# A change to a kernel

A Trainium2 kernel in raw Bass. Each change is traced through the code before it is run; then its result is given, and at the end why.

## The inputs

From the reference program:

~~~python
D_MODEL = 1024
BATCH = 1
SEQ = 256
DEPTH = 2
CHUNK = 64
D_MIX = D_MODEL
GM_WIDTH = D_MIX // 2
GM_HEADS = 8
GM_HEAD_DIM = GM_WIDTH // GM_HEADS
GM_BLOCK = 128
SB_WIDTH = D_MIX - GM_WIDTH
SB_HEADS = 8
SB_HEAD_DIM = SB_WIDTH // SB_HEADS
SB_BLOCK = 128
IN_COLS = 2 * GM_WIDTH + 3 * SB_WIDTH
PEER_HEADS = 8
PEER_QUERY_DIM = 256
PEER_HALF = PEER_QUERY_DIM // 2
N_KEYS = 128
N_EXPERTS = N_KEYS * N_KEYS
PEER_TOPK = 16
PEER_BLOCK = 128
ADA_SCALE = 0.5
EPS = 1e-6
N_EVEN = (DEPTH + 1) // 2
N_ODD = DEPTH // 2
D_FF = 2816
FFN_RES = 0.5
NORM_EPS = 1e-6
POOL_WINDOWS = (2, 4, 8, 16)
N_POOL_GROUPS = 4
POOL_WIDTH = D_MODEL // 2
POOL_GROUP = POOL_WIDTH // N_POOL_GROUPS
CONV_WIDTH = D_MODEL // 2
CONV_KERNEL = 31
AB_IN = POOL_WIDTH + 2 * CONV_WIDTH
AB_OUT = POOL_WIDTH + CONV_WIDTH
N_HEADS = 16
HEAD_DIM = 64
ATTN_WIDTH = N_HEADS * HEAD_DIM
N_IDX_HEADS = 8
IDX_DIM = 64
TOPK_MAX = 256
Q_BLOCK = 128
C_IN = sum(C_SPLITS)
REL_BUCKETS = 32
REL_MAX_DIST = 128
def setup_inputs(seed=0):
    out = dict(first_inputs(seed))
    for name, value in second_inputs(seed + 1).items():
        if name != "x":
            out[name + "_2"] = value
    for name, value in third_inputs(seed + 2).items():
        if name != "x":
            out[name + "_3"] = value
    return out
def setup_inputs(seed=0):
    import zlib
    import numpy as np
    out = dict(_drawn_inputs(seed))
    spreads = {}
    factors = {'d_skip_3': 2.758}
    for name, (base, spread) in spreads.items():
        noise = np.random.default_rng([zlib.crc32(name.encode()), seed]).standard_normal(out[name].shape)
        drawn = base * np.exp(spread * noise) if base else spread * noise
        out[name] = __import__('jax').numpy.asarray(drawn.astype(out[name].dtype))
    for name, factor in factors.items():
        out[name] = (out[name] * factor).astype(out[name].dtype)
    return out
~~~

## The kernel

This version passes the check below. Parts that the changes do not touch are left out, as marked.

~~~python
from collections import namedtuple
from contextlib import ExitStack, contextmanager
import math
import numpy as np
import concourse.bass as bass
from concourse import mybir
ALU = mybir.AluOpType
ACT = mybir.ActivationFunctionType
AX = mybir.AxisListType
F32 = mybir.dt.float32
F32R = mybir.dt.float32r
I32 = mybir.dt.int32
U32 = mybir.dt.uint32
P = 128
D = 1024
KT = D // P
SEQ = 256
NB = SEQ // P
HALF = D // 2
RING = 6
SLOT = 2048
BANK = 512
# ... lines 23 to 25 left out
EPS = 1e-6
# ... lines 27 to 29 left out
HEADS = 8
TOPK = 16
SIDE_RING = 6
SIDE_COLS = 1024
SIDE_GROUP = 2
SPLIT = 4
PAIR = 2
URING = 10
VRING = 10
# ... lines 39 to 52 left out
    before = i[:, None] < i[None, :]
# ... lines 54 to 93 left out
class Program:
    def __init__(self, nc, a):
        self.nc, self.a = nc, a
        self.ctx = ExitStack()
        self.n_stage = 0
    def sb(self, name, shape, dt=F32, ctx=None):
        if ctx is not None:
            name = f"{name}_{self.n_stage}"
        return (ctx or self.ctx).enter_context(self.nc.sbuf_tensor(name, shape, dt))
    def place(self):
        nc = self.nc
        consts, where = shape_constants()
        self.X = self.sb("X", [P, NB, D])
        self.hT = self.sb("hT", [P, KT, SEQ])
# ... lines 108 to 112 left out
        self.ident = table("ident")
        self.anti = table("anti")
        self.upto = table("upto")
        self.after = table("after")
        self.from_ = table("from_")
        self.ones = table("ones")
# ... lines 119 to 122 left out
        self.neghalf = table("neghalf")
# ... lines 124 to 130 left out
        self.xn = self.sb("xn", [P, NB, D])
        self.cact = self.sb("cact", [P, KT])
        self.first_mod = self.sb("first_mod", [P, 2 * KT])
        self.mod = self.sb("mod", [P, 48])
        self.modA = self.sb("modA", [P, 2, KT])
        self.gate = self.sb("gate", [P, 2, D])
        self.PS = self.ctx.enter_context(nc.psum_tensor("PS", [P, 8, BANK], F32))
        self.banks = [[nc.alloc_semaphore(f"stage{b}_{i}") for i in range(24)] for b in range(2)]
        self.w_landed = [nc.alloc_semaphore(f"w_landed{i}") for i in range(RING)]
        self.w_used = nc.alloc_semaphore("w_used")
# ... lines 141 to 143 left out
        self.v_landed = [nc.alloc_semaphore(f"v_landed{i}") for i in range(VRING)]
# ... lines 145 to 148 left out
    def col(self, name, j=0):
        for g, rows in enumerate(PARAM_GROUPS):
            at = 0
            for n, count in rows:
                if n == name:
                    return self.prm[:, g, at + j:at + count]
                at += count
        raise KeyError(name)
# ... lines 157 to 214 left out
    def load_weights(self, sp, name, side=None, hold=None, ahead=RING):
# ... lines 216 to 218 left out
        side_first, first = self.side_issued, self.issued
        for n in range(first, last):
            due = side_last if name == "ahead" else side_first + -(-(side_last - side_first) * 3 * (n - first + 1) // (2 * (last - first)))
            self.load_side(sp, min(due, side_last))
            if hold and n == end:
                sp.wait_ge(*hold)
            if n >= RING:
                sp.wait_ge(self.w_used, n - RING + 1)
            slot = self.ring[:, n % RING, :]
            kind, what = self.chunks[n]
            if kind == "lin":
                for at, w, width, src in what:
                    dst = slot[:, 0:4 * width].rearrange("p (k n) -> p k n", k=4)[:, :, at:at + w]
                    sp.dma_start(dst, src).then_inc(self.w_landed[n % RING], 16)
            else:
                dst = slot.rearrange("p (k n) -> p k n", k=2)
                sp.dma_start(dst, what).then_inc(self.w_landed[n % RING], 16)
# ... lines 236 to 241 left out
    def load_side(self, sp, upto):
        for n in range(self.side_issued, upto):
            if n >= SIDE_RING:
                sp.wait_ge(self.side_used, n - SIDE_RING + 1)
# ... lines 246 to 262 left out
    def sum_columns(self, out, v):
        for k in range(KT):
            ins = self.nc.tensor.matmul(out[:, k:k + 1], self.side_acc[:, v, k * P:(k + 1) * P], self.ones[:, 0:1],
                                        start=True, stop=True, skip_group_check=True)
        return ins
    def sum_spread(self, bank, v):
        for h in range(2):
            ins = self.nc.tensor.matmul(self.PS[:, bank + h, :], self.ones, self.side_acc[:, v, h * BANK:(h + 1) * BANK],
                                        start=True, stop=True)
        return ins
    def place_side(self, ctx, count):
        self.side_ring = self.sb("ada_ring", [P, SIDE_RING, SIDE_COLS], ctx=ctx)
        self.side_acc = self.sb("ada_sums", [P, 6, D], ctx=ctx)
        self.side_end += count
    def take(self, pe):
        n = self.taken
        self.taken += 1
# ... lines 280 to 286 stand in the diff
        self.base = self.taken
        names = names.split()
        assert len(names) <= len(mine)
        with nc.Block(no_gpsimd_drain=True) as block:
            @block.gpsimd
            def _(pool):
                nc.gpsimd.sem_clear(range(other[0].num, other[-1].num + 1))
# ... lines 294 to 300 stand in the diff
        for b in range(NB):
            nc.vector.tensor_tensor_reduce(self.xn[:, b, :], self.X[:, b, :], self.X[:, b, :], 1.0 / D, EPS,
                                           ALU.mult, ALU.add, self.ms[:, b:b + 1])
        nc.vector.drain().then_inc(S.n_ms, 1)
        if between:
            between()
        ve.wait_ge(S.n_rstd, 1)
        for b in range(NB):
            nc.vector.tensor_scalar(self.xn[:, b, :], self.X[:, b, :], self.rstd[:, b:b + 1], None,
                                    ALU.mult).then_inc(S.n_xn, 1)
        self.evacuate_tiles(ve, nc.vector, S, 1, scale, shift)
    def norm_gpsimd(self, pool, S):
        pool.wait_ge(S.n_ms, 1)
        self.nc.gpsimd.tensor_tensor(self.rstd[:], self.ms[:], self.neghalf[:, 0:NB], ALU.pow).then_inc(S.n_rstd, 1)
# ... lines 315 to 323 stand in the diff
                for j in range(4):
                    k = 4 * g + j
# ... lines 326 to 332 stand in the diff
                eng.wait_ge(S.n_tr, 2 * b + g + 1)
                for j in range(4):
                    k = 4 * g + j
                    out = self.hT[:, k, b * P:(b + 1) * P]
                    src = self.PS[:, 4 + 2 * b + g, j * P:(j + 1) * P]
                    bias = shift[:, k:k + 1] if shift is not None else 0.0
                    if odd:
                        if shift is None:
                            ins = ops.tensor_scalar(out, src, scale[:, k:k + 1], None, ALU.mult)
                        else:
                            ins = ops.tensor_scalar(out, src, scale[:, k:k + 1], bias, ALU.mult, ALU.add)
                    elif shift is None:
                        ins = ops.activation(out, src, ACT.Copy, scale=scale[:, k:k + 1])
                    else:
                        ins = ops.activation(out, src, ACT.Identity, bias=bias, scale=scale[:, k:k + 1])
                ins.then_inc(first if first is not None and b == 0 else S.n_hT, 1)
# ... lines 349 to 351 left out
    def project(self, pe, S, jobs, actT, kts, first=0):
        nc = self.nc
        for j, (kind, w) in enumerate(jobs, first):
            pair = 2 * (j % 2)
            if j >= 2:
                pe.wait_ge((S.p_free0, S.p_free1)[j % 2], 2 * (j // 2))
            for g in range(kts // 4):
                slot = self.take(pe)[:, 0:4 * w].rearrange("p (k n) -> p k n", k=4)
                for kk in range(4):
                    k = 4 * g + kk
                    if kind == "T":
                        for b in range(NB):
                            ins = nc.tensor.matmul(self.PS[:, pair + b, 0:w], actT[:, k, b * P:(b + 1) * P],
                                                   slot[:, kk, :], start=(k == 0), stop=(k == kts - 1),
                                                   skip_group_check=True)
# ... lines 367 to 374 left out
        self.half_slots, self.ahead, self.plain = slots, 0, ()
# ... lines 376 to 381 left out
    def weights_hi(self, act, S, first, last):
        for n in range(self.base + first, self.base + last):
            i = n % self.half_slots
            act.wait_ge(self.w_landed[n % RING], self.landed_at[n])
# ... lines 386 to 388 left out
            self.nc.scalar.copy(self.w_hi_ring[:, i, :], self.ring[:, n % RING, :]).then_inc(S.w_hi, 1)
# ... lines 390 to 395 left out
    def tokens_hi(self, act, S, hh):
        act.drain()
        for g in range(2):
            if g == 1:
                act.wait_ge(S.n_hT, self.N_HT)
            self.nc.scalar.copy(hh[:, 4 * g:4 * g + 4, 0, :], self.hT[:, 4 * g:4 * g + 4, :]).then_inc(S.h_hi, 1)
# ... lines 402 to 407 left out
    def project_halves(self, pe, S, jobs, tok_hi, tok_lo, kts, first=0, ready=None):
        nc = self.nc
        for j, kind in enumerate(jobs, first):
            pair = 2 * (j % 2)
            if j >= 2:
                pe.wait_ge((S.p_free0, S.p_free1)[j % 2], 2 * (j // 2))
            for g in range(kts // 4):
# ... lines 415 to 422 left out
                for kk in range(4):
                    k = 4 * g + kk
                    st, sp = k == 0, k == kts - 1
# ... lines 426 to 431 left out
                    else:
                        for t in range(4):
                            out, col = self.PS[:, pair + t // 2, (t % 2) * SEQ:(t % 2 + 1) * SEQ], slice(t * P, (t + 1) * P)
# ... lines 435 to 440 left out
    def bank(self, j, e):
# ... lines 442 to 444 left out
    def load_constants(self):
        nc, a = self.nc, self.a
        with ExitStack() as ctx, self.stage("rows turned turned_out") as (block, S):
# ... lines 448 to 451 left out
            for g, group in enumerate(PARAM_GROUPS):
                at = 0
                for name, count in group:
                    src = a[name]
# ... lines 456 to 459 left out
            def _(sp):
                sp.wait_ge(loads, 16 * len(dmas))
                self.load_side(sp, SIDE_RING)
            @block.vector
            def _(ve):
                nc.vector.memset(rows[:], 0.0).then_inc(S.rows, 1)
                ve.wait_ge(S.turned, 1)
                for g in range(len(PARAM_GROUPS)):
                    ins = nc.vector.tensor_copy(self.prm[:, g, :], self.PS[:, g, 0:P])
                ins.then_inc(S.turned_out, 1)
            @block.scalar
            def _(act):
                act.wait_ge(S.rows, 1)
                for dst, src in dmas:
                    act.dma_start(dst, src).then_inc(loads, 16)
                act.wait_ge(loads, 16 * len(dmas))
            @block.tensor
            def _(pe):
                pe.wait_ge(loads, 16 * len(dmas))
                for g in range(len(PARAM_GROUPS)):
                    ins = nc.tensor.transpose(self.PS[:, g, 0:P], rows[:, g, :], self.ident)
                ins.then_inc(S.turned, 1)
    def ada_start(self):
        nc = self.nc
        group = KT * SIDE_GROUP
        with self.stage("silu summed columns", "ahead", side=group) as (block, S):
            @block.scalar
            def _(act):
                nc.scalar.activation(self.cact[:], self.col("c"), ACT.Silu).then_inc(S.silu, 1)
                act.wait_ge(S.columns, 1)
                nc.scalar.copy(self.first_mod[:], self.PS[:, 0, 0:2 * KT])
            @block.vector
            def _(ve):
                ve.wait_ge(S.silu, 1)
                self.sum_side(ve, group)
                nc.vector.drain().then_inc(S.summed, 1)
            @block.tensor
            def _(pe):
                pe.wait_ge(S.summed, 1)
                self.sum_columns(self.PS[:, 0, 0:KT], 0)
                self.sum_columns(self.PS[:, 0, KT:2 * KT], 1).then_inc(S.columns, 1)
                self.keep_clock(1, 14)
    def ffn(self, name, gain=None, layer_norm=None, after=4, gain_next=None):
        nc = self.nc
        with ExitStack() as ctx, self.stage(
# ... lines 505 to 524 left out
            def product(out, left, right, start, stop, terms=((0, 0), (0, 1), (1, 0))):
                for a_, b_ in terms:
                    ins = nc.tensor.matmul(out, left[a_], right[b_], start=start and a_ + b_ == 0, stop=stop and a_ == 1,
                                           skip_group_check=True)
                return ins
            def halves(c):
# ... lines 531 to 761 left out
            def _(pool):
                if layer_norm:
                    self.layer_norm_gpsimd(pool, S)
                else:
                    self.norm_gpsimd(pool, S)
    def copy_tiles(self, eng, copy, S, odd):
        for b in range(NB):
            eng.wait_ge(S.n_tr, 2 * b + odd + 1)
            copy(self.hT[:, 4 * odd:4 * odd + 4, b * P:(b + 1) * P],
                 self.PS[:, 4 + 2 * b + odd, :].rearrange("p (k n) -> p k n", k=4)).then_inc(S.n_hT, 1)
    def layer_norm_scalar(self, act, S):
        for b in range(NB):
            act.wait_ge(S.l_mu, b + 1)
            self.nc.scalar.activation(self.hT[:, 4 * b:4 * b + 4, :].rearrange("p k n -> p (k n)"), self.X[:, b, :], ACT.Square,
                                      bias=self.negmu[:, b:b + 1], accum_out=self.ms[:, b:b + 1])
            self.nc.scalar.drain().then_inc(S.l_ms, 1)
    def layer_norm_gpsimd(self, pool, S):
        nc = self.nc
        for b in range(NB):
            pool.wait_ge(S.l_var, b + 1)
            nc.gpsimd.tensor_tensor(self.rstd[:, b:b + 1], self.mu[:, b:b + 1], self.neghalf[:, b:b + 1], ALU.pow).then_inc(S.l_rstd, 1)
    def layer_norm_center(self, lnp, b):
        self.nc.vector.scalar_tensor_tensor(self.xn[:, b, :], self.X[:, b, :], self.negmu[:, b:b + 1], lnp[:, 0, :], ALU.add, ALU.mult)
    def layer_norm_variance(self, ve, S, b):
        ve.wait_ge(S.l_ms, b + 1)
        self.nc.vector.tensor_scalar(self.mu[:, b:b + 1], self.ms[:, b:b + 1], 1.0 / D, LN_EPS, ALU.mult, ALU.add).then_inc(S.l_var, 1)
# ... lines 788 to 790 left out
    def load_final_gain(self, act, gain):
        act.dma_start(self.gate[:, 0, :], gain.partition_broadcast(P)).then_inc(self.gain_landed, 16)
        self.gains += 1
    def final_norm(self, lead):
        nc = self.nc
        with self.stage("ms rstd done") as (block, S):
            g = self.gate[:, 0, :]
            @block.tensor
            def _(pe):
                self.keep_clock(0, lead)
# ... lines 801 to 812 left out
            def _(pool):
                pool.wait_ge(S.ms, 1)
                nc.gpsimd.tensor_tensor(self.rstd[:], self.ms[:], self.neghalf[:, 0:NB], ALU.pow).then_inc(S.rstd, 1)
    def store(self, out):
        nc = self.nc
        stored = nc.alloc_semaphore("stored")
        with self.stage("") as (block, S):
            @block.scalar
            def _(act):
                act.dma_start(out[0].rearrange("(b p) d -> p b d", p=P), self.X[:]).then_inc(stored, 16)
                act.wait_ge(stored, 16)
    def mixer(self, l):
        nc, a = self.nc, self.a
        with ExitStack() as ctx:
            U = self.sb("gelu_u", [P, NB, HALF], ctx=ctx)
            V = self.sb("gelu_v", [P, NB, HALF], ctx=ctx)
            QT = self.sb("stick_qT", [P, 4, SEQ], ctx=ctx)
            KT_ = self.sb("stick_kT", [P, 4, SEQ], ctx=ctx)
            SV = self.sb("stick_v", [P, NB, HALF], ctx=ctx)
# ... lines 832 to 841 stand in the diff
                    self.norm_tensor(pe, S)
                    pe.wait_ge(S.n_hT, self.N_HT)
                    self.project(pe, S, jobs, self.hT, KT)
                    self.keep_clock(4, 6)
                @block.scalar
                def _(act):
                    act.dma_start(vgain[:], a["gm_vnorm"][l].partition_broadcast(P)).then_inc(side, 16)
                    act.dma_start(ws[:], a["gm_ws"][l].rearrange("h t s -> t h s")).then_inc(side, 16)
                    for i, v in enumerate((2, 5)):
                        act.dma_start(self.gate[:, i, :], a["ada_b"][l, v * D:(v + 1) * D].partition_broadcast(P)).then_inc(side, 16)
                    self.norm_scalar(act, S, self.modA[:, 0, :], self.mod[:, 0:KT])
                    for j, dst in enumerate((U, V)):
# ... lines 854 to 859 stand in the diff
                @block.vector
                def _(ve):
                    nc.vector.tensor_tensor(self.mod[:, 0:2 * KT], self.first_mod[:], bias[:, 0:2 * KT], ALU.add)
                    nc.vector.drain()
                    nc.vector.scalar_tensor_tensor(self.modA[:, 0, :], self.mod[:, KT:2 * KT], 1.0,
                                                   self.col("norm_mix")[:, KT * l:KT * (l + 1)], ALU.add, ALU.mult)
                    self.norm_vector(ve, S, self.modA[:, 0, :], self.mod[:, 0:KT])
                    left = 2 * group
                    for j, dst, scale in ((2, QT, 0.125), (3, KT_, 1.0)):
                        count = left * 5 // 8 if j == 2 else left // 2
                        self.sum_side(ve, count)
                        left -= count
                        self.leave(ve, j)
# ... lines 873 to 888 stand in the diff
                ab = self.sb("stick_abs", [P, AHEAD, W3], ctx=inner)
                sp = self.sb("stick_softplus", [P, AHEAD, W3], ctx=inner)
# ... lines 891 to 913 stand in the diff
                        pe.wait_ge(S.att, h + 1)
                        A = at[:, h % 2, :]
# ... lines 916 to 952 stand in the diff
                    def log_keep(h):
                        i = h % AHEAD
                        act.wait_ge(S.scores, h + 1)
                        nc.scalar.activation(ab[:, i, :], self.PS[:, z_banks[i], 0:W3], ACT.Abs)
                        nc.scalar.drain()
                        nc.scalar.activation(sp[:, i, :], ab[:, i, :], ACT.Exp, scale=-1.0)
                        nc.scalar.drain()
                        nc.scalar.activation(sp[:, i, :], sp[:, i, :], ACT.Ln, bias=1.0).then_inc(S.sp, 1)
                    def weights(h):
                        act.wait_ge(S.expo, h + 1)
# ... lines 963 to 975 stand in the diff
                        i = h % AHEAD
                        ve.wait_ge(S.sp, h + 1)
                        nc.vector.scalar_tensor_tensor(sp[:, i, :], self.PS[:, z_banks[i], 0:W3], 0.0, sp[:, i, :], ALU.max, ALU.add)
                        nc.vector.drain()
                        nc.vector.scalar_tensor_tensor(keep[:, i, :], sp[:, i, :], -1.0, self.strict3, ALU.mult,
                                                       ALU.mult).then_inc(S.keep, 1)
                    def exponents(h):
                        ve.wait_ge(S.summed, h + 1)
                        if h >= 2:
# ... lines 985 to 1055 stand in the diff
                        self.sum_columns(self.PS[:, 4, KT:2 * KT], 1).then_inc(S.columns, 1)
                    self.keep_clock(6, 5)
                @block.scalar
                def _(act):
                    act.wait_ge(S.n_xn, 1)
                    self.norm_scalar(act, S, gains[:], None)
                    if l == 0:
                        act.wait_ge(S.columns, 1)
                        nc.scalar.copy(self.first_mod[:], self.PS[:, 4, 0:2 * KT])
                @block.vector
# ... lines 1066 to 1081 stand in the diff
                    self.gated_residual(ve, S, 0, ctx)
                @block.gpsimd
                def _(pool):
                    pool.wait_ge(S.n_ms, 1)
                    nc.gpsimd.tensor_tensor(rs4[:], ms4[:], self.neghalf[:, 0:4], ALU.pow).then_inc(S.n_rstd, 1)
    def gated_residual(self, ve, S, which, ctx):
        nc = self.nc
        for j in range(2):
            c = slice(j * BANK, (j + 1) * BANK)
            self.leave(ve, j)
            for b in range(NB):
                nc.vector.tensor_tensor(self.xn[:, b, c], self.bank(j, b), self.gate[:, which, c],
                                        ALU.mult).then_inc(self.freed(S, j), 1)
# ... lines 1095 to 1103 left out
    def peer(self, l):
        nc, a = self.nc, self.a
        with ExitStack() as ctx:
# ... lines 1107 to 1112 left out
            side = nc.alloc_semaphore(f"peer_side{l}")
            LISTS = 2 * PAIR
# ... lines 1115 to 1128 left out
            shifted = self.sb("gate_shifted", [P, PAIR, TOPK], ctx=ctx)
# ... lines 1130 to 1139 left out
            def columns(p):
# ... lines 1141 to 1144 left out
            summed = [n for n in range(slots) if n not in tail]
# ... lines 1146 to 1172 left out
            def pairs(ve, S, p):
# ... lines 1174 to 1179 left out
                nc.vector.tensor_tensor(shifted[:, r], ts[:, r], ts[:, r, 0:1].to_broadcast([P, heads, TOPK]),
                                        ALU.subtract).then_inc(S.shifted, 1)
# ... lines 1182 to 1204 left out
            def gates(ve, S, p):
# ... lines 1206 to 1220 left out
            with self.stage(
                    "n_ms n_rstd n_xn n_tr n_hT0 n_hT p_free0 p_free1 back keysT keysT_out half scores score_out "
                    "queries shifted expd ids dots gelu weights diag tail", f"peer_q{l}",
                    hold=slot_landed(self.v_landed, VRING, (l + 1) * slots - 4)) as (block, S):
                QT = self.sb("peer_qT", [P, 2, LISTS, SEQ], ctx=ctx)
# ... lines 1226 to 1239 left out
                def _(pe):
                    def scores(j, first, last, blocks=range(NB)):
                        for b in blocks:
                            for i in range(first, last):
                                ins = nc.tensor.matmul(self.PS[:, 4 + b, i * P:(i + 1) * P],
                                                       QT[:, j % 2, i, b * P:(b + 1) * P], keysT[:, i % 2, :],
                                                       start=True, stop=True)
                            ins.then_inc(S.scores, 1)
# ... lines 1248 to 1257 left out
                    def half(e, lo, hi):
                        for k in range(KT):
                            for t in range(2):
                                c = (2 * e + t) * P
                                ins = nc.tensor.matmul(self.PS[:, e, t * SEQ + lo:t * SEQ + hi], wq[k // 4][:, k % 4, c:c + P],
                                                       self.hT[:, k, lo:hi], start=(k == 0 and t == 0 and lo == 0), stop=(k == KT - 1),
                                                       skip_group_check=True)
# ... lines 1265 to 1476 left out
    def pool_conv(self):
        nc, a = self.nc, self.a
        PAD = KERN - 1
        with ExitStack() as ctx:
# ... lines 1481 to 1488 left out
            side = nc.alloc_semaphore("pool_w_landed")
# ... lines 1490 to 1495 left out
                def _(pe):
                    self.norm_tensor(pe, S, lead=23, pause=11)
                    self.project_halves(pe, S, ["F"] * 3, hh[:, :, 0, :], hh[:, :, 1, :], KT, ready=S.h_lo)
                    self.keep_clock(7, 9)
# ... lines 1500 to 1527 left out
                def _(pool):
                    self.norm_gpsimd(pool, S)
            with self.stage("diag conv_pe pool_in pool_mm pool_out mean_mm centred var_mm c_var c_rstd c_diag c_spread zn conv_out sq w_hi w_lo y_pool y_hi y_conv") as (block, S):
# ... lines 1531 to 1538 left out
                sq = sig
                taps = self.col("conv_w_2").rearrange("p (j c) -> p j c", c=4)
                bias = self.col("conv_b_2")
# ... lines 1542 to 1651 left out
                def _(pool):
                    pool.wait_ge(S.c_var, 1)
                    nc.gpsimd.tensor_tensor(self.rstd[:], self.ms[:], self.neghalf[:, 0:NB], ALU.pow).then_inc(S.c_rstd, 1)
            self.output_projection("ab_out", YT_hi, YT_lo, 2)
    def output_projection(self, name, YT_hi, YT_lo, ahead):
        self.ahead = ahead
        with self.stage("p_free0 p_free1 w_hi w_lo", name) as (block, S):
            @block.tensor
            def _(pe):
                self.project_halves(pe, S, ["T"] * 2, YT_hi, YT_lo, KT)
            @block.scalar
            def _(act):
                self.weights_hi(act, S, self.ahead, 4)
            @block.vector
            def _(ve):
                self.weights_lo(ve, S, self.ahead, 4)
                self.plain_residual(ve, S)
    def attention(self, block, S, ctx, heads, dh, QT, KT_, V, mask, bias, YT_hi, YT_lo):
        nc = self.nc
        W3 = 3 * P
        AHEAD = 4
# ... lines 1673 to 1682 left out
        def _(pe):
            def scores(h):
# ... lines 1685 to 1693 left out
            def turn(h):
# ... lines 1695 to 1697 left out
                T, p = self.PS[:, 2 + h % 2, :], lg[:, h % AHEAD, :]
# ... lines 1699 to 1701 left out
            def values(h):
# ... lines 1703 to 1707 left out
                nc.tensor.matmul(O[:, P:SEQ], V[:, 1, c], pT[:, h % 2, SEQ:W3], start=False, stop=True,
                                 skip_group_check=True).then_inc(S.a_val, 1)
# ... lines 1710 to 1781 left out
    def sparse_attention(self):
        nc, a = self.nc, self.a
        W3 = 3 * P
        AH = 16
        with ExitStack() as ctx:
            QT = self.sb("dsa_qT", [P, KT, SEQ], ctx=ctx)
            KT_ = self.sb("dsa_kT", [P, KT, SEQ], ctx=ctx)
# ... lines 1789 to 1934 left out
                def _(pool):
                    self.norm_gpsimd(pool, S)
# ... lines 1937 to 1941 left out
                def _(pe):
                    pe.wait_ge(side, 48)
# ... lines 1944 to 2126 left out
                def _(pool):
                    for n, (c, g) in enumerate(work):
                        if n >= 2:
                            pool.wait_ge(S.seg, n - 1)
                        for r in range(SSM_R // 2):
                            h = SSM_R * g + r
                            ins = nc.gpsimd.tensor_scalar(lhs[:, n % 2, r, :], self.after, DA[:, c, h:h + 1], None, ALU.mult)
                        ins.then_inc(S.lhs, 1)
# ... lines 2135 to 2237 left out
    def mamba_output(self, ctx, XS, YS, QT, KT_, V, hh):
# ... lines 2239 to 2241 left out
        with ExitStack() as inner, self.stage("p_free0 p_free1 w_hi w_lo z z_used g_ms g_rstd g_y turned scaled out_hi out_lo", "ssm_z") as (block, S):
# ... lines 2243 to 2249 left out
            ZJOBS, QJOBS, KJOBS, AHEAD = 4, 2, 2, 2
# ... lines 2251 to 2344 left out
            def _(pool):
                pool.wait_ge(S.g_ms, 1)
                nc.gpsimd.tensor_tensor(grs[:], gms[:], self.neghalf[:, 0:NB * SSM_G], ALU.pow).then_inc(S.g_rstd, 1)
        self.ahead = 2
        with self.stage("p_free0 p_free1 w_hi w_lo", "ssm_out") as (block, S):
            @block.tensor
            def _(pe):
                self.project_halves(pe, S, ["T"] * 2, YT_hi, YT_lo, 16)
            @block.scalar
            def _(act):
                self.weights_hi(act, S, self.ahead, 6)
                for j in range(2):
                    self.weights_hi(act, S, 6 + 3 * j, 9 + j)
                    self.leave(act, j, per=4)
                    for e in range(2):
                        nc.scalar.copy(YS[:, e, j * BANK:(j + 1) * BANK], self.bank(j, e)).then_inc(self.freed(S, j), 1)
            @block.vector
            def _(ve):
                self.weights_lo(ve, S, self.ahead, 10)
# ... lines 2364 to 2370 left out
        side = nc.alloc_semaphore("moba_side")
# ... lines 2372 to 2374 left out
        self.ahead = 2
# ... lines 2376 to 2381 left out
            def _(pe):
                self.project_halves(pe, S, ["T"] * 4, hh[:, :, 0, :], hh[:, :, 1, :], KT)
                self.project_halves(pe, S, ["T"] * 2, YT_hi, YT_lo, KT, first=4)
                self.keep_clock(7, 9)
# ... lines 2386 to 2421 left out
        self.ahead = 1
# ... lines 2423 to 2436 left out
            def _(act):
                for i in range(4):
                    g, b = i // 2, i % 2
                    act.wait_ge(S.n_tr, i + 1)
                    nc.scalar.copy(hh[:, 4 * g:4 * g + 4, 0, b * P:(b + 1) * P],
                                   self.PS[:, 4 + 2 * b + g, :].rearrange("p (k n) -> p k n", k=4)).then_inc(S.h_hi, 1)
                self.weights_hi(act, S, self.ahead, 4)
                self.layer_norm_scalar(act, S)
# ... lines 2445 to 2475 left out
            def _(pool):
                self.layer_norm_gpsimd(pool, S)
# ... lines 2478 to 2519 left out
~~~

## The check

Each version is built for the chip and then run in the instruction-level simulator with its race detector on. The run must end, and the outputs must be finite and agree with the reference within bounds. A version can fail by a data race, a semaphore race, a deadlock, NaN or inf, wrong values, a read of memory that it has not written, or a refusal by the build. The simulator fills memory that was never written with NaN and refuses most reads of bytes that still belong to an earlier tile.

## Change 1, to the kernel above

~~~diff
--- before.py
+++ after.py
@@ -280,7 +280,7 @@
         pe.wait_ge(self.w_landed[n % RING], self.landed_at[n])
         return self.ring[:, n % RING, :]
     @contextmanager
-    def stage(self, names, weights=None, side=None, hold=None):
+    def stage(self, names, weights=None, side=None, hold=None, ahead=RING):
         nc = self.nc
         mine, other = self.banks[self.n_stage % 2], self.banks[(self.n_stage + 1) % 2]
         self.n_stage += 1
@@ -294,7 +294,7 @@
             if weights or side is not None:
                 @block.sync
                 def _(sp):
-                    self.load_weights(sp, weights, side, hold, 2 if hold else RING)
+                    self.load_weights(sp, weights, side, hold, 2 if hold else ahead)
             yield block, namedtuple("StageSemaphores", names)(*mine[:len(names)])
     def norm_vector(self, ve, S, scale, shift, between=None):
         nc = self.nc
@@ -315,9 +315,9 @@
     def keep_clock(self, bank, count):
         for _ in range(count):
             self.nc.tensor.matmul(self.PS[:, bank, 0:P], self.ones, self.ident, start=True, stop=True, skip_group_check=True)
-    def norm_tensor(self, pe, S, src=None, lead=17, pause=4):
+    def norm_tensor(self, pe, S, src=None, lead=17, pause=4, bank=2):
         nc = self.nc
-        self.keep_clock(2, lead)
+        self.keep_clock(bank, lead)
         for b in range(NB):
             pe.wait_ge(S.n_xn, b + 1)
             for g in range(2):
@@ -326,7 +326,7 @@
                     ins = nc.tensor.transpose(self.PS[:, 4 + 2 * b + g, j * P:(j + 1) * P],
                                               (src or self.xn)[:, b, k * P:(k + 1) * P], self.ident)
                 ins.then_inc(S.n_tr, 1)
-        self.keep_clock(2, pause)
+        self.keep_clock(bank, pause)
     def evacuate_tiles(self, eng, ops, S, odd, scale, shift, first=None):
         for b in range(NB):
             for g in (odd,):
@@ -832,10 +832,17 @@
             Y = self.sb("mixed", [P, NB, D], ctx=ctx)
             vgain = self.sb("v_gain", [P, HALF], ctx=ctx)
             ws = self.sb("gm_w", [P, HEADS, P], ctx=ctx)
+            sq = self.sb("v_squares", [P, NB, HALF], ctx=ctx)
+            vms = self.sb("v_ms", [P, NB * HEADS], ctx=ctx)
+            vrs = self.sb("v_rstd", [P, NB * HEADS], ctx=ctx)
+            v3 = lambda t: t.rearrange("p b (h c) -> p (b h) c", h=HEADS)
+            halves = Y[:].rearrange("p b (g n) -> p (b g) n", g=2)
+            ms4 = self.sb("group_ms", [P, 4], ctx=ctx)
             side = nc.alloc_semaphore(f"mixer_side{l}")
             group = KT * SIDE_GROUP
             bias = self.col("ada_b")[:, 6 * KT * l:]
-            with self.stage("n_ms n_rstd n_xn n_tr n_hT p_free0 p_free1", f"mix_in{l}", side=2 * group) as (block, S):
+            with self.stage("n_ms n_rstd n_xn n_tr n_hT p_free0 p_free1 v_ms v_rstd", f"mix_in{l}", side=2 * group,
+                            ahead=4) as (block, S):
                 jobs = [("T", 512), ("T", 512), ("F", 512), ("F", 512), ("T", 512)]
                 @block.tensor
                 def _(pe):
@@ -854,6 +861,7 @@
                         self.leave(act, j)
                         for e in range(2):
                             nc.scalar.activation(dst[:, e, :], self.bank(j, e), ACT.Gelu_apprx_tanh).then_inc(self.freed(S, j), 1)
+                    nc.scalar.preload_act_table_set("natural_log_exp_and_others")
                     self.leave(act, 4)
                     for e in range(2):
                         nc.scalar.copy(SV[:, e, :], self.bank(4, e)).then_inc(self.freed(S, 4), 1)
@@ -873,16 +881,28 @@
                         for e in range(2):
                             nc.vector.tensor_scalar(dst[:, 2 * e:2 * e + 2, :].rearrange("p t n -> p (t n)"),
                                                     self.bank(j, e), scale, None, ALU.mult).then_inc(self.freed(S, j), 1)
+                        if j == 2:
+                            ve.wait_ge(S.p_free1, 2)
+                            nc.vector.tensor_tensor(sq[:], V[:], V[:], ALU.mult)
+                            nc.vector.drain()
+                            nc.vector.tensor_reduce(vms[:], v3(sq[:]), AX.X, ALU.add)
+                            nc.vector.drain()
+                            nc.vector.tensor_scalar(vms[:], vms[:], 1.0 / 64, EPS, ALU.mult, ALU.add).then_inc(S.v_ms, 1)
+                        else:
+                            ve.wait_ge(S.v_rstd, 1)
+                            nc.vector.tensor_tensor(v3(V[:]), v3(V[:]), vrs[:].unsqueeze(2).to_broadcast([P, NB * HEADS, 64]), ALU.mult)
+                            nc.vector.drain()
+                            ve.wait_ge(side, 64)
+                            nc.vector.tensor_tensor(V[:], V[:], vgain[:].unsqueeze(1).to_broadcast([P, NB, HALF]), ALU.mult)
                     self.sum_side(ve, left)
                 @block.gpsimd
                 def _(pool):
                     self.norm_gpsimd(pool, S)
-            with ExitStack() as inner, self.stage("scores sp keep summed expo att pv wT wT_out v_ms v_rstd v_hat gated gated_out gate_sum ada_sum",
+                    pool.wait_ge(S.v_ms, 1)
+                    nc.gpsimd.tensor_tensor(vrs[:], vms[:], self.neghalf[:, 0:NB * HEADS], ALU.pow).then_inc(S.v_rstd, 1)
+            with ExitStack() as inner, self.stage("scores sp keep summed expo att pv wT wT_out gated mixed column3 column4", f"attention{l}",
                             side=0 if l == 0 else None) as (block, S):
                 wT = self.sb("gm_wT", [P, HEADS, P], ctx=inner)
-                sq = self.sb("v_squares", [P, NB, HALF], ctx=inner)
-                vms = self.sb("v_ms", [P, NB * HEADS], ctx=inner)
-                vrs = self.sb("v_rstd", [P, NB * HEADS], ctx=inner)
                 W3 = 3 * P
                 AHEAD = 4
                 z_banks = (0, 1, 6, 7)
@@ -891,23 +911,24 @@
                 keep = self.sb("stick_keep", [P, AHEAD, W3], ctx=inner)
                 lg = self.sb("stick_log", [P, 2, W3], ctx=inner)
                 at = self.sb("stick_att", [P, 2, W3], ctx=inner)
-                v3 = lambda t: t.rearrange("p b (h c) -> p (b h) c", h=HEADS)
                 @block.tensor
                 def _(pe):
-                    def scores(h):
-                        r, t, Z = 64 * (h % 2), h // 2, self.PS[:, z_banks[h % AHEAD], :]
-                        if h >= AHEAD:
-                            pe.wait_ge(S.expo, h - AHEAD + 1)
-                        nc.tensor.matmul(Z[:, 0:SEQ], KT_[r:r + 64, t, 0:P], QT[r:r + 64, t, :], start=True, stop=False,
-                                         skip_group_check=True)
-                        nc.tensor.matmul(Z[:, SEQ:W3], KT_[r:r + 64, t, P:SEQ], QT[r:r + 64, t, P:SEQ], start=False,
-                                         stop=False, skip_group_check=True).then_inc(S.scores, 1)
+                    def scores(*heads):
+                        for h in heads:
+                            if h >= AHEAD:
+                                pe.wait_ge(S.expo, h - AHEAD + 1)
+                        for c, q in ((0, slice(0, SEQ)), (1, slice(P, SEQ))):
+                            for h in heads:
+                                r, t, Z = 64 * (h % 2), h // 2, self.PS[:, z_banks[h % AHEAD], :]
+                                ins = nc.tensor.matmul(Z[:, 0:SEQ] if c == 0 else Z[:, SEQ:W3], KT_[r:r + 64, t, c * P:(c + 1) * P],
+                                                       QT[r:r + 64, t, q], start=(c == 0), stop=False, skip_group_check=True)
+                                if c == 1:
+                                    ins.then_inc(S.scores, 1)
                     def sums(h):
                         Z, lk = self.PS[:, z_banks[h % AHEAD], :], keep[:, h % AHEAD, :]
                         pe.wait_ge(S.keep, h + 1)
-                        nc.tensor.matmul(Z[:, 0:SEQ], self.from_, lk[:, 0:SEQ], start=False, stop=True, skip_group_check=True)
-                        nc.tensor.matmul(Z[:, P:SEQ], self.ones, lk[:, SEQ:W3], start=False, stop=True, skip_group_check=True)
-                        nc.tensor.matmul(Z[:, SEQ:W3], self.from_, lk[:, SEQ:W3], start=False, stop=True,
+                        nc.tensor.matmul(Z[:, 0:W3], self.from_, lk[:, 0:W3], start=False, stop=True, skip_group_check=True)
+                        nc.tensor.matmul(Z[:, P:SEQ], self.ones, lk[:, SEQ:W3], start=False, stop=True,
                                          skip_group_check=True).then_inc(S.summed, 1)
                     def values(h):
                         c = slice(64 * h, 64 * h + 64)
@@ -916,37 +937,32 @@
                         nc.tensor.matmul(self.PS[:, 2, c], A[:, 0:P], SV[:, 0, c], start=True, stop=True)
                         nc.tensor.matmul(self.PS[:, 3, c], A[:, P:SEQ], SV[:, 0, c], start=True, stop=False)
                         nc.tensor.matmul(self.PS[:, 3, c], A[:, SEQ:W3], SV[:, 1, c], start=False, stop=True).then_inc(S.pv, 1)
-                    for h in range(AHEAD - 1):
-                        scores(h)
-                    pe.wait_ge(side, 64)
+                    scores(0, 1)
+                    scores(2, 3)
+                    self.sum_columns(self.PS[:, 4, 0:KT], 3).then_inc(S.column3, 1)
                     for h in range(HEADS):
-                        ins = nc.tensor.transpose(self.PS[:, 4 + h // 4, (h % 4) * P:(h % 4 + 1) * P], ws[:, h, :], self.ident)
-                    ins.then_inc(S.wT, 1)
-                    for h in range(HEADS):
-                        if h + AHEAD - 1 < HEADS:
-                            scores(h + AHEAD - 1)
                         sums(h)
                         if h == 0:
-                            self.keep_clock(2, 4)
+                            pe.wait_ge(S.column3, 2)
+                            pe.wait_ge(side, 64)
+                            for g in range(HEADS):
+                                ins = nc.tensor.transpose(self.PS[:, 4 + g // 4, (g % 4) * P:(g % 4 + 1) * P], ws[:, g, :], self.ident)
+                            ins.then_inc(S.wT, 1)
+                            self.keep_clock(2, 2)
                         if h >= 1:
                             values(h - 1)
-                        if h == 5:
+                        if h + AHEAD < HEADS:
+                            scores(h + AHEAD)
+                        if h == 3:
                             pe.wait_ge(S.wT_out, 1)
-                            pe.wait_ge(S.v_hat, 1)
-                            for b in range(NB):
-                                for g in range(HEADS):
-                                    c = slice(64 * g, 64 * g + 64)
-                                    ins = nc.tensor.matmul(self.PS[:, 4 + b, c], wT[:, g, :], V[:, b, c], start=True, stop=True)
+                            for g in range(HEADS):
+                                c = slice(64 * g, 64 * g + 64)
+                                out = self.PS[:, 4 + g // 4, (g % 4) * P:(g % 4 + 1) * P].rearrange("p (b c) -> p b c", b=NB)
+                                ins = nc.tensor.matmul(out, wT[:, g, :], V[:, :, c], start=True, stop=True)
                             ins.then_inc(S.gated, 1)
-                        if h == 7:
-                            pe.wait_ge(S.expo, 6)
-                            self.sum_spread(0, 5)
-                            pe.wait_ge(S.expo, 7)
-                            for i, v in enumerate((3, 4)):
-                                ins = self.sum_columns(self.PS[:, 6, i * KT:(i + 1) * KT], v)
-                            ins.then_inc(S.ada_sum, 1)
-                            pe.wait_ge(S.gated_out, 1)
-                            self.sum_spread(4, 2).then_inc(S.gate_sum, 1)
+                    pe.wait_ge(S.expo, 5)
+                    self.sum_columns(self.PS[:, 0, 0:KT], 4).then_inc(S.column4, 1)
+                    pe.wait_ge(S.mixed, 1)
                     values(HEADS - 1)
                 @block.scalar
                 def _(act):
@@ -963,13 +979,12 @@
                         if h >= 2:
                             act.wait_ge(S.pv, h - 1)
                         nc.scalar.activation(at[:, h % 2, :], lg[:, h % 2, :], ACT.Exp).then_inc(S.att, 1)
-                    nc.scalar.preload_act_table_set("natural_log_exp_and_others")
-                    log_keep(0)
-                    log_keep(1)
+                    for h in range(3):
+                        log_keep(h)
                     for h in range(HEADS):
-                        if h + 2 < HEADS:
-                            log_keep(h + 2)
                         weights(h)
+                        if h + 3 < HEADS:
+                            log_keep(h + 3)
                 @block.vector
                 def _(ve):
                     def keeps(h):
@@ -985,71 +1000,62 @@
                             ve.wait_ge(S.att, h - 1)
                         nc.vector.tensor_tensor(lg[:, h % 2, :], self.PS[:, z_banks[h % AHEAD], 0:W3], self.strict3_add,
                                                 ALU.add).then_inc(S.expo, 1)
+                    def shifted(v, columns):
+                        c = slice(v * KT, (v + 1) * KT)
+                        return nc.vector.tensor_tensor(self.mod[:, c], columns, bias[:, c], ALU.add)
                     def gate_step(h):
-                        if h == 0:
-                            nc.vector.tensor_tensor(sq[:], V[:], V[:], ALU.mult)
-                        elif h == 1:
-                            nc.vector.tensor_reduce(vms[:], v3(sq[:]), AX.X, ALU.add)
-                            nc.vector.drain()
-                            nc.vector.tensor_scalar(vms[:], vms[:], 1.0 / 64, EPS, ALU.mult, ALU.add).then_inc(S.v_ms, 1)
-                        elif h == 2:
+                        if h == 1:
                             ve.wait_ge(S.wT, 1)
                             nc.vector.tensor_copy(wT[:].rearrange("p (g h) n -> p g (h n)", g=2), self.PS[:, 4:6, :])
                             nc.vector.drain()
                             nc.vector.memset(wT[64:128, :, 0:64], 0.0).then_inc(S.wT_out, 1)
-                        elif h == 3:
-                            ve.wait_ge(S.v_rstd, 1)
-                            nc.vector.tensor_tensor(v3(V[:]), v3(V[:]), vrs[:].unsqueeze(2).to_broadcast([P, NB * HEADS, 64]), ALU.mult)
                         elif h == 4:
-                            ve.wait_ge(side, 64)
-                            nc.vector.tensor_tensor(V[:], V[:], vgain[:].unsqueeze(1).to_broadcast([P, NB, HALF]),
-                                                    ALU.mult).then_inc(S.v_hat, 1)
-                    def gate_outputs():
-                        ve.wait_ge(S.gated, 1)
-                        bias = self.col("gm_bs")[:, HEADS * l:HEADS * (l + 1)].unsqueeze(2).to_broadcast([P, HEADS, 64])
-                        for b in range(NB):
-                            nc.vector.tensor_tensor(sq[:, b, :].rearrange("p (h c) -> p h c", h=HEADS),
-                                                    self.PS[:, 4 + b, :].rearrange("p (h c) -> p h c", h=HEADS), bias, ALU.add)
-                        nc.vector.drain().then_inc(S.gated_out, 1)
-                        nc.vector.tensor_tensor(Y[:, :, 0:HALF], sq[:], U[:], ALU.mult)
-                    def residual_gate(i, bank):
-                        g = self.gate[:, i, :].rearrange("p (h n) -> p h n", n=BANK)
-                        return nc.vector.tensor_tensor(g, self.PS[:, bank:bank + 2, :], g, ALU.add)
+                            ve.wait_ge(S.gated, 1)
+                            for q in range(2):
+                                spatial = self.col("gm_bs")[:, HEADS * l + 4 * q:HEADS * l + 4 * q + 4]
+                                nc.vector.tensor_tensor(sq[:, :, q * SEQ:(q + 1) * SEQ].rearrange("p b (h c) -> p h b c", h=4),
+                                                        self.PS[:, 4 + q, :].rearrange("p (h b c) -> p h b c", h=4, b=NB),
+                                                        spatial.unsqueeze(2).unsqueeze(3).to_broadcast([P, 4, NB, 64]), ALU.add)
+                        elif h == 5:
+                            nc.vector.tensor_tensor(Y[:, :, 0:HALF], sq[:], U[:], ALU.mult)
+                        elif h == 6:
+                            for i in (0, 2):
+                                nc.vector.tensor_tensor_reduce(self.xn[:, i // 2, 0:HALF], halves[:, i, :], halves[:, i, :], 1.0 / HALF, EPS,
+                                                               ALU.mult, ALU.add, ms4[:, i:i + 1])
                     keeps(0)
+                    ve.wait_ge(S.column3, 1)
+                    shifted(3, self.PS[:, 4, 0:KT]).then_inc(S.column3, 1)
                     keeps(1)
                     for h in range(HEADS):
+                        exponents(h)
                         if h + 2 < HEADS:
                             keeps(h + 2)
-                        exponents(h)
                         nc.vector.drain()
                         gate_step(h)
-                        if h == 6:
-                            gate_outputs()
-                    ve.wait_ge(S.ada_sum, 1)
-                    residual_gate(1, 0)
-                    nc.vector.tensor_tensor(self.mod[:, 3 * KT:5 * KT], self.PS[:, 6, 0:2 * KT], bias[:, 3 * KT:5 * KT], ALU.add)
+                    ve.wait_ge(S.pv, HEADS - 1)
+                    most = slice(0, 64 * (HEADS - 1)), slice(64 * (HEADS - 1), HALF)
+                    nc.vector.tensor_copy(Y[:, :, HALF:HALF + most[0].stop], self.PS[:, 2:4, most[0]]).then_inc(S.mixed, 1)
+                    ve.wait_ge(S.column4, 1)
+                    shifted(4, self.PS[:, 0, 0:KT])
                     nc.vector.drain()
                     nc.vector.scalar_tensor_tensor(self.modA[:, 1, :], self.mod[:, 4 * KT:5 * KT], 1.0,
                                                    self.col("norm_ffn")[:, KT * l:KT * (l + 1)], ALU.add, ALU.mult)
-                    ve.wait_ge(S.gate_sum, 1)
-                    residual_gate(0, 4)
                     ve.wait_ge(S.pv, HEADS)
-                    nc.vector.tensor_copy(Y[:, :, HALF:D], self.PS[:, 2:4, :])
-                @block.gpsimd
-                def _(pool):
-                    pool.wait_ge(S.v_ms, 1)
-                    nc.gpsimd.tensor_tensor(vrs[:], vms[:], self.neghalf[:, 0:NB * HEADS], ALU.pow).then_inc(S.v_rstd, 1)
-            with self.stage("n_ms n_rstd n_xn n_tr n_hT p_free0 p_free1 summed columns", f"mix_out{l}",
+                    nc.vector.tensor_copy(Y[:, :, HALF + most[0].stop:D], self.PS[:, 2:4, most[1]])
+            with self.stage("n_ms n_rstd n_xn n_tr n_hT p_free0 p_free1 summed columns spread gates", f"mix_out{l}",
                             side=group if l == 0 else None) as (block, S):
-                ms4 = self.sb("group_ms", [P, 4], ctx=ctx)
                 rs4 = self.sb("group_rstd", [P, 4], ctx=ctx)
-                halves = Y[:].rearrange("p b (g n) -> p (b g) n", g=2)
                 gains = self.sb("group_gains", [P, KT], ctx=ctx)
                 @block.tensor
                 def _(pe):
-                    self.norm_tensor(pe, S, src=Y, lead=19)
+                    self.sum_spread(6, 5).then_inc(S.spread, 1)
+                    self.sum_spread(2, 2).then_inc(S.spread, 1)
+                    pe.wait_ge(S.gates, 1)
+                    self.norm_tensor(pe, S, src=Y, lead=3, pause=4, bank=0)
                     pe.wait_ge(S.n_hT, self.N_HT)
-                    self.project(pe, S, [("T", 512)] * 2, self.hT, KT)
+                    self.project(pe, S, [("T", 512)], self.hT, KT)
+                    pe.wait_ge(S.gates, 2)
+                    self.project(pe, S, [("T", 512)], self.hT, KT, first=1)
                     if l == 0:
                         pe.wait_ge(S.summed, 1)
                         self.sum_columns(self.PS[:, 4, 0:KT], 0)
@@ -1066,16 +1072,22 @@
                 def _(ve):
                     for i, name in enumerate(("out_norm_a", "out_norm_b")):
                         nc.vector.tensor_copy(gains[:, 4 * i:4 * i + 4], self.col(name)[:, 4 * l:4 * l + 4])
-                    for i in range(4):
-                        nc.vector.tensor_tensor_reduce(self.xn[:, i // 2, (i % 2) * HALF:(i % 2 + 1) * HALF], halves[:, i, :], halves[:, i, :], 1.0 / HALF, EPS,
+                    def residual_gate(i, bank):
+                        ve.wait_ge(S.spread, 2 - i)
+                        g = self.gate[:, i, :].rearrange("p (h n) -> p h n", n=BANK)
+                        nc.vector.tensor_tensor(g, self.PS[:, bank:bank + 2, :], g, ALU.add).then_inc(S.gates, 1)
+                    for i in (1, 3):
+                        nc.vector.tensor_tensor_reduce(self.xn[:, i // 2, HALF:D], halves[:, i, :], halves[:, i, :], 1.0 / HALF, EPS,
                                                        ALU.mult, ALU.add, ms4[:, i:i + 1])
                     nc.vector.drain().then_inc(S.n_ms, 1)
+                    residual_gate(1, 6)
                     ve.wait_ge(S.n_rstd, 1)
                     for i in range(4):
                         ins = nc.vector.tensor_scalar(halves[:, i, :], halves[:, i, :], rs4[:, i:i + 1], None, ALU.mult)
                         if i % 2:
                             ins.then_inc(S.n_xn, 1)
                     self.evacuate_tiles(ve, nc.vector, S, 1, gains[:], None)
+                    residual_gate(0, 2)
                     if l == 0:
                         self.sum_side(ve, group)
                         nc.vector.drain().then_inc(S.summed, 1)
~~~

### Trace

**Step 1. Hunks in order.**
- `stage` takes `ahead=RING` and hands `2 if hold else ahead` to `load_weights`.
- `norm_tensor` takes `bank`, the target of its clock matmuls.
- The mixer moves `sq`, `vms`, `vrs` and `v3` to the outer context, and `halves` and `ms4` earlier. `mix_in` gains `v_ms`, `v_rstd` and `ahead=4`.
- `mix_in` ACT preloads the exp/ln set. `mix_in` vector normalises V. `mix_in` Pool raises `vms` to a power.
- The attention stage names weights `attention{l}`, pairs scores, merges two sums, and moves the transposes, spatial matmuls, column sums and ACT lookahead. New semaphores are `mixed`, `column3`, `column4`.
- Vector `gate_step` is rescheduled. Half of `ms4` is made in attention.
- `mix_out` takes over `sum_spread` (banks 6,7 and 2,3) and `residual_gate`, with `spread` and `gates`. The projection is split in two.

**Step 2. Loader.** `mix_in` has five jobs of two chunks, so ten. With six already issued for l = 0, `last` falls from 16 to 14 and eight chunks share 32 side loads: the due marks are 6, 12, 18, 24, 30, 32. Vector consumes 20 side chunks before `leave(ve, j)` for job 2, whose chunks 4 and 5 are already in the ring. It has consumed 26 before job 3, which needs chunks 6 and 7 (due 12). No cycle. The lookup of `attention{l}` in `load_weights` is in left-out lines, so it cannot be judged. If the stage only tops the ring up to six, its slots need uses that `mix_in` already made.

**Step 3. V in mix_in.** Could `ve.wait_ge(S.p_free1, 2)` be met by the wrong increments? Job 1 is V, and ACT increments `p_free1` twice through `self.freed(S, j)`. Vector's own `p_free1` increments come at job 3, later. So the value 2 means both blocks of V are written. `sq`, `vms` and the in-place scale are separated by `nc.vector.drain()`. Pool waits for `v_ms`, and vector waits for `v_rstd`. The two V products have a drain between them. `vgain` lies behind `side` ≥ 64, four DMAs of 16. The ACT preload stands after the Gelus; a copy is in every table set, as the Trainium skill's ScalarE page says. This closes.

**Step 4. PE in attention.** `scores(0, 1)` writes banks 0 and 1, `scores(2, 3)` banks 6 and 7. Heads of a pair use rows 0–63 and 64–127, but separate banks, so the row-tile rule for one bank is kept. Each bank gets one `start` at c = 0. c = 1 finds clear bits and overwrites. `sums` then adds over 0:384 and over 128:256 with all bits set, which equals the three old matmuls.

`column3`: PE makes 1, vector waits 1, reads bank 4 and makes 2. PE waits 2 before the transposes into 4 and 5. Vector cannot raise it before PE does. Closed.

**Step 5. Loop by hand.** h = 0: `sums(0)` needs keep 1, the transposes follow, and `scores(4)` needs expo 1, which comes from `exponents(0)`. h = 1: `sums(1)` needs keep 2 (present), `values(0)` needs att 1, `scores(5)` expo 2. Vector h = 1 needs wT 1, from PE h = 0. h = 3: `sums(3)`, `values(2)` (att 3, where `weights(2)` needs pv 1), `scores(7)` (expo 4), then `wT_out` from vector h = 1.
ACT runs `log_keep(h + 3)` after `weights(h)`. It needs scores h + 4, issued in PE trip h − 1 behind expo h. Vector at h = 7 needs summed 8 and att 6. No cycle. Slots of `sp` and `keep` are rewritten only behind expo or summed.

**Step 6. Spatial output.** Four heads times (b, c) = 2 × 64 fill 512 columns of a bank. Vector reads `"p (h b c) -> p h b c"` and writes `sq` as `"p b (h c) -> p h b c"`, three free dimensions with the same counts, and `spatial` is broadcast to them. One PSUM input only. Y is written at h = 5, after that trip's drain, and `halves` 0 and 2 are read at h = 6 after another. Values agree.

**Step 7. Attention tail.** Expo 5 frees bank 0 (heads 0 and 4) for `sum_columns(..., 4)`. Vector waits pv 7, copies 448 columns of banks 2 and 3, and increments `mixed`. PE waits for it before `values(7)`. That matmul's `start` clears bits, not data, and the other columns were already copied. `shifted(4)` reads bank 0 while PE works in 2 and 3. A drain precedes `modA`.

**Step 8. mix_out banks.** `sum_spread(6, 5)` makes spread 1. `residual_gate(1, 6)` waits `2 - i` = 1, reads 6 and 7, and makes gates 1. PE holds `norm_tensor` (banks 4–7, clock in bank 0) behind it. `residual_gate(0, 2)` waits spread 2, reads banks 2 and 3, and makes gates 2, and only then does job 1 write them. The `ms4` columns 1 and 3 join 0 and 2 before the drain and `n_ms`. No bank is contested.

**Step 9. Vector neighbours of the moved gate.** Who orders the write of `self.gate[:, 0, :]` before its read? `residual_gate(0, 2)` ends in `tensor_tensor(g, ..., g, ALU.add).then_inc(S.gates, 1)`. For l = 0, `sum_side` and `nc.vector.drain()` follow. For any other l that branch is skipped, and the next call is `self.gated_residual(ve, S, 0, ctx)`: `self.leave(ve, 0)`, then a product reading `self.gate[:, 0, 0:512]`, bytes just written by the previous vector instruction.

Vector itself waits on no `gates` value. PE waits on gates 2 only before job 1. So job 1's result, which `leave(ve, 1)` presumably awaits, is ordered, while job 0 is issued before that wait and says nothing about the gate. The body of `leave` is left out; its printed uses are waits for a job's product. Before the change the gate was finished in the attention stage, with a stage end in between.

The Trainium skill's VectorE page states that the pipeline flush does not make a same-engine read after a write safe: a semaphore or an intervening vector operation removes the stale read. On the printed lines neither stands here.

**Step 10. Remaining places.** `sq` grows the outer context by 4096 bytes, but it was live beside the attention buffers already; the total cannot be formed. The `column4`, `mixed` and `spread` counts each have one producer. The removed `v_hat`, `gated_out`, `gate_sum` and `ada_sum` leave no wait behind.

**Step 11. Weighing.** Waits, banks and layouts close. What stays open is the half-row gate read in the later layer, unordered on every schedule unless the unseen `leave` drains. The unseen `attention{l}` lookup is a lesser doubt. The forecast is a data race on `gate`.

Verdict before the run: it fails with a data race (chance of passing: 27 in 100).

### Result

The version failed with a data race.

~~~text
RaceCondition: Single-core race (core 0)
READ(gate) without proper synchronization with prior op WRITE(gate) which is DVE instruction #1240, but this READ is only synchronized with DVE instructions through #1239.
Prior Instruction I-6842 : DVE TensorTensor wait:S[stage0_9]>=2 out=[dt.float32@gate_set:[[2048, 128], [1, 1024]]] in=[dt.float32@PS_set+1024:[[4096, 128], [1, 1024]], dt.float32@gate_set:[[2048, 128], [1, 1024]]] op=AluOpType.add  update:S[stage0_10]++1
Current Instruction I-6844 : DVE TensorTensor wait:S[w_used]>=34 out=[dt.float32@xn_set:[[2048, 128], [1, 512]]] in=[dt.float32@PS_set:[[4096, 128], [1, 512]], dt.float32@gate_set:[[2048, 128], [1, 512]]] op=AluOpType.mult  update:S[stage0_5]++1
~~~

## Trying a fix

Step 9 found this fault. I-6842, DVE #1240, is `residual_gate(0, 2)` with gates as `stage0_10`. I-6844 is `gated_residual`'s first product, held only by `w_used` at 34 and ordered through #1239. A drain after the gate write covers every layer.

~~~diff
--- before.py
+++ after.py
@@ -1089,4 +1089,5 @@
                     self.evacuate_tiles(ve, nc.vector, S, 1, gains[:], None)
                     residual_gate(0, 2)
+                    nc.vector.drain()
                     if l == 0:
                         self.sum_side(ve, group)
~~~

The drain stands between the write of `gate` and the first product that reads it, also where the `l == 0` branch is skipped. It changes no semaphore count and takes no space; PE still gets gates 2 from the add itself, so no cycle arises. The same mixer code has already run for layer 0. What remains is a fault after I-6844 in the later stages, or wrong values, which the race kept from being compared. Chance of passing: 89 in 100.

The patched version passed the check.

The pass confirms that draining after `residual_gate(0, 2)` closes the race and that no later fault was hidden in the simulator; the patched version was not run on a chip. The patch cures the fault and keeps the whole change. For `l == 0` the new drain is spare, since the branch's own drain already stood before the read. An `else` drain or a vector wait for `gates` 2 are other places, both untried.

## Why change 1 failed

The rule that decides the case is in the message and on the Trainium skill's VectorE page: program order does not protect a same-engine read after a write. A wait for PE's work on job 0 cannot stand in, because PE began that job without waiting for this add. Before the change the gate was finished in the attention stage, and the end of that stage lay between the write and the read.

On a chip the harm is unclear: the page measured stale scalars and stale tail columns, while this read starts at the head of a 1024-column write. Not run.

The trace in hindsight. Step 9 decided it, and its account of the write, the read, the skipped branch and PE's late wait holds. Step 11 left a doubt, "unless the unseen `leave` drains"; the message settles it, since the synchronization it reports stops one instruction short of the add. Step 9's remark that job 1's result is ordered rests on the same left-out body. Step 2 rests on left-out loader lines for where issuing stops; the patched version has the same `attention{l}` stage and `ahead=4`, so its doubt about that lookup is settled for the simulator.

To carry over. When a vector write is moved to just before its reader on the same engine, check every branch for a drain or a wait that covers that very write. A wait on another engine's progress covers only the vector instructions which that engine had waited for, directly or through another engine, before that progress.
